# MLP up-projection reordered around two seven-product blocks, with the other column groups worked between the block products

A Trainium2 kernel in Tile, reviewed for correctness before it was run.

## The reference

~~~python
import jax, jax.numpy as jnp
from jax import lax
import numpy as np
D_MODEL = 1024
BATCH = 1
SEQ = 256
DEPTH = 2
POOL_WINDOWS = (2, 4, 8, 16)
POOL_GROUPS = len(POOL_WINDOWS)
POOL_GROUP_DIM = D_MODEL // POOL_GROUPS
POOL_WIDTH = POOL_GROUPS * POOL_GROUP_DIM
ATTN_GROUPS = ((128, 1), (512, 4), (2048, 16))
HEADS_PER_GROUP = 4
N_HEADS = HEADS_PER_GROUP * len(ATTN_GROUPS)
HEAD_DIM = D_MODEL // 8
ATTN_WIDTH = N_HEADS * HEAD_DIM
ATTN_OUT = HEADS_PER_GROUP * HEAD_DIM
Q_BLOCK = 64
NEG_INF = -1e30
N_BUCKETS = 32
MAX_DISTANCE = 1024
D_FF = ((8 * D_MODEL // 3 + 255) // 256) * 256
CONV_WIDTH = 3
EPS = 1e-6
SPLITS = [int(s) for s in np.cumsum([POOL_WIDTH, ATTN_WIDTH, ATTN_WIDTH, ATTN_WIDTH, D_MODEL])]
IN_WIDTH = POOL_WIDTH + 3 * ATTN_WIDTH + 2 * D_MODEL
kernel_name = "hybrid_pool_dilated_attn_convffn_encoder"
def _rmsnorm(x, g):
    xf = x.astype(jnp.float32)
    y = xf * lax.rsqrt(jnp.mean(xf * xf, axis=-1, keepdims=True) + EPS)
    return (y * g.astype(jnp.float32)).astype(x.dtype)
def _t5_buckets(rel):
    n = -rel
    half = N_BUCKETS // 2
    ret = (n < 0).astype(np.int32) * half
    n = np.abs(n)
    max_exact = half // 2
    large = max_exact + (np.log(np.maximum(n, 1) / max_exact)
                         / np.log(MAX_DISTANCE / max_exact) * (half - max_exact)).astype(np.int32)
    large = np.minimum(large, half - 1)
    return (ret + np.where(n < max_exact, n, large)).astype(np.int32)
def _centred_mean(u, window):
    S = u.shape[1]
    c = jnp.pad(jnp.cumsum(u.astype(jnp.float32), axis=1), ((0, 0), (1, 0), (0, 0)))
    i = np.arange(S)
    lo = np.clip(i - window // 2, 0, S)
    hi = np.clip(i - window // 2 + window, 0, S)
    count = (hi - lo).astype(np.float32)
    return ((c[:, hi] - c[:, lo]) / count[None, :, None]).astype(u.dtype)
def _dilated_group(q, k, v, bias, window, dilation):
    B, S, H, Dh = q.shape
    half = window // (2 * dilation)
    offs = dilation * np.arange(-half, half + 1)
    pad = half * dilation
    k_pad = jnp.pad(k, ((0, 0), (pad, pad), (0, 0), (0, 0)))
    v_pad = jnp.pad(v, ((0, 0), (pad, pad), (0, 0), (0, 0)))
    t = np.arange(Q_BLOCK)
    scale = HEAD_DIM ** -0.5
    def block(q0):
        pos = q0 + t[:, None] + offs[None, :]
        valid = (pos >= 0) & (pos < S)
        idx = pos + pad
        kb = jnp.take(k_pad, idx, axis=1)
        vb = jnp.take(v_pad, idx, axis=1)
        qb = lax.dynamic_slice_in_dim(q, q0, Q_BLOCK, axis=1)
        logits = jnp.einsum('bqhd,bqkhd->bhqk', qb, kb,
                            preferred_element_type=jnp.float32) * scale
        logits = logits + bias.astype(jnp.float32)[None, :, None, :]
        logits = jnp.where(valid[None, None], logits, NEG_INF)
        lse = jax.nn.logsumexp(logits, axis=-1)
        p = jnp.exp(logits - lse[..., None]).astype(vb.dtype)
        o = jnp.einsum('bhqk,bqkhd->bqhd', p, vb)
        return o, lse
    starts = jnp.arange(S // Q_BLOCK, dtype=jnp.int32) * Q_BLOCK
    o, lse = lax.map(block, starts)
    o = o.transpose(1, 0, 2, 3, 4).reshape(B, S, H, Dh)
    lse = lse.transpose(1, 0, 3, 2).reshape(B, S, H)
    return o, lse
def _token_mixer(xn, w_in, w_pool, pool_scale, w_a, w_b, w_o, rel_bias):
    B, S, _ = xn.shape
    u, q, k, v, g_pool, g_attn = jnp.split(xn @ w_in, SPLITS, axis=-1)
    ug = u.reshape(B, S, POOL_GROUPS, POOL_GROUP_DIM)
    pooled = jnp.stack([_centred_mean(ug[:, :, gi], w) for gi, w in enumerate(POOL_WINDOWS)], axis=2) - ug
    pool_out = jnp.einsum('bsgc,gcd->bsgd', pooled, w_pool).reshape(B, S, POOL_WIDTH) * pool_scale
    q = q.reshape(B, S, N_HEADS, HEAD_DIM)
    k = k.reshape(B, S, N_HEADS, HEAD_DIM)
    v = v.reshape(B, S, N_HEADS, HEAD_DIM)
    outs, lses = [], []
    for gi, (window, dilation) in enumerate(ATTN_GROUPS):
        hs = slice(gi * HEADS_PER_GROUP, (gi + 1) * HEADS_PER_GROUP)
        half = window // (2 * dilation)
        buckets = _t5_buckets(dilation * np.arange(-half, half + 1))
        bias = rel_bias[buckets][:, hs].T
        o_g, lse_g = _dilated_group(q[:, :, hs], k[:, :, hs], v[:, :, hs], bias, window, dilation)
        outs.append(o_g)
        lses.append(lse_g)
    wts = jax.nn.softmax(jnp.stack(lses, axis=0), axis=0)
    attn = jnp.einsum('gbsh,gbshd->bshd', wts, jnp.stack(outs, axis=0).astype(jnp.float32))
    attn_out = attn.astype(xn.dtype).reshape(B, S, ATTN_OUT)
    merged = jax.nn.sigmoid(g_pool) * (pool_out @ w_a) + jax.nn.sigmoid(g_attn) * (attn_out @ w_b)
    return merged @ w_o
def _conv_ffn(xn, w_up, conv_w, conv_b, w_down):
    a, gval = jnp.split(xn @ w_up, 2, axis=-1)
    a = lax.conv_general_dilated(a, conv_w[:, None, :], window_strides=(1,),
                                 padding=((CONV_WIDTH // 2, CONV_WIDTH // 2),),
                                 dimension_numbers=('NWC', 'WIO', 'NWC'),
                                 feature_group_count=D_FF) + conv_b
    return (jax.nn.gelu(a) * gval) @ w_down
def setup_inputs(seed: int = 0) -> dict:
    key = jax.random.key(seed)
    ks = jax.random.split(key, 16)
    f32 = jnp.float32
    def nrm(k, shape, scale):
        return jax.random.normal(k, shape, f32) * scale
    return {
        "x": nrm(ks[0], (BATCH, SEQ, D_MODEL), 1.0),
        "w_in": nrm(ks[1], (DEPTH, D_MODEL, IN_WIDTH), D_MODEL ** -0.5),
        "w_pool": nrm(ks[2], (DEPTH, POOL_GROUPS, POOL_GROUP_DIM, POOL_GROUP_DIM), POOL_GROUP_DIM ** -0.5),
        "pool_scale": 1.0 + nrm(ks[3], (DEPTH, POOL_WIDTH), 0.02),
        "w_a": nrm(ks[4], (DEPTH, POOL_WIDTH, D_MODEL), POOL_WIDTH ** -0.5),
        "w_b": nrm(ks[5], (DEPTH, ATTN_OUT, D_MODEL), ATTN_OUT ** -0.5),
        "w_o": nrm(ks[6], (DEPTH, D_MODEL, D_MODEL), D_MODEL ** -0.5),
        "norm1": 1.0 + nrm(ks[7], (DEPTH, D_MODEL), 0.02),
        "norm2": 1.0 + nrm(ks[8], (DEPTH, D_MODEL), 0.02),
        "w_up": nrm(ks[9], (DEPTH, D_MODEL, 2 * D_FF), D_MODEL ** -0.5),
        "conv_w": nrm(ks[10], (DEPTH, CONV_WIDTH, D_FF), CONV_WIDTH ** -0.5),
        "conv_b": nrm(ks[11], (DEPTH, D_FF), 0.01),
        "w_down": nrm(ks[12], (DEPTH, D_FF, D_MODEL), D_FF ** -0.5),
        "rel_bias": nrm(ks[13], (N_BUCKETS, N_HEADS), 0.2),
        "norm_f": 1.0 + nrm(ks[14], (D_MODEL,), 0.02),
    }
def reference(x, w_in, w_pool, pool_scale, w_a, w_b, w_o, norm1, norm2,
              w_up, conv_w, conv_b, w_down, rel_bias, norm_f):
    h = x
    for layer in range(DEPTH):
        h = h + _token_mixer(_rmsnorm(h, norm1[layer]), w_in[layer], w_pool[layer], pool_scale[layer],
                             w_a[layer], w_b[layer], w_o[layer], rel_bias)
        h = h + _conv_ffn(_rmsnorm(h, norm2[layer]), w_up[layer], conv_w[layer], conv_b[layer], w_down[layer])
    return _rmsnorm(h, norm_f)
_drawn_inputs = setup_inputs
def setup_inputs(seed=0):
    import zlib
    import numpy as np
    out = dict(_drawn_inputs(seed))
    spreads = {}
    factors = {'pool_scale': 4.464,
     'norm1': 3.899,
     'norm2': 2.82,
     'conv_b': 8.0,
     'rel_bias': 3.55,
     'norm_f': 2.887}
    for name, (base, spread) in spreads.items():
        noise = np.random.default_rng([zlib.crc32(name.encode()), seed]).standard_normal(out[name].shape)
        drawn = base * np.exp(spread * noise) if base else spread * noise
        out[name] = __import__('jax').numpy.asarray(drawn.astype(out[name].dtype))
    for name, factor in factors.items():
        out[name] = (out[name] * factor).astype(out[name].dtype)
    return out
~~~

## The kernel before

This version passed the check below.

Parts that the change does not touch are left out, as marked.

~~~python
from contextlib import ExitStack
import numpy as np
import concourse.bass as bass
import concourse.tile as tile
from concourse import mybir
from concourse._compat import with_exitstack
from concourse.masks import make_identity
F32 = mybir.dt.float32
F32R = mybir.dt.float32r
AF = mybir.ActivationFunctionType
ALU = mybir.AluOpType
AX = mybir.AxisListType
P = 128
D = 1024
S = 256
DEPTH = 2
KD = D // P
HD = 128
HPG = 4
NG = 3
NH = HPG * NG
AW = NH * HD
DFF = 2816
NF = DFF // P
EPS = 1e-6
NEG = -(2.0**100)
WINDOWS = (2, 4, 8, 16)
PAD = 8
C_Q, C_K, C_V, C_GP, C_GA = 1024, 1024 + AW, 1024 + 2 * AW, 1024 + 3 * AW, 2048 + 3 * AW
NT = 5
WARM = ((P,) * 6, (P,))
POOLS = {("q", 1): (2, 2), ("k", 1): (0, 2)}
GROUPS = (("u", 1), ("u", 0), ("q", 0), ("k", 0), ("q", 2), ("k", 2), ("q", 1), ("k", 1))
NQ = NF // 4
MLP_GROUPS = (
    ("g", 0), ("a", 1), ("g", 1), ("a", 2), ("g", 2), ("w", 3), ("b", 20), ("a", 4), ("g", 4),
    ("d", 8), ("d", 12), ("d", 16), ("d", 20),
)
PAIR_PLACES = (
    (11, 14), (14, 16), (19, 22), (21, 23), (46, 48), (49, 51), (52, 54), (55, 57), (60, 62), (63, 65), (58, 60),
)
BLOCK = (
    ("11", 0), ("11", 1), "d", "d", ("T1", 0), ("T1", 1), "d", "d", ("22", 0), ("22", 1), "d", "d",
    ("T2", 0), ("T2", 1), "d", "d", ("T3", 0), ("T3", 1), ("21", 0), ("21", 1), ("T4", 0), ("T4", 1),
)
VALUES = {
# ... lines 47 to 52 left out
SUMS = {"22": "T2", "T2": "T3", "21": "T4"}
HALVES = (slice(0, 512), slice(512, D))
SEGMENTS = (HALVES, (slice(0, 512), slice(512, 768), slice(768, D)))
# ... lines 56 to 93 left out
class Weights:
    RAW, SLOTS, LOOK = 3, 6, 3
    def __init__(self, tc, pool, idle, small):
        self.tc, self.nc, self.pool, self.idle, self.small = tc, tc.nc, pool, idle, small
        self.loads, self.pieces = [], []
        self.n_loaded, self.n_split, self.n_got = 0, 0, 0
        self.raw, self.split = {}, {}
        self.live = set()
        self.behind, self.later = (), []
        self.last, self.rests = [None, None], {}
        self.at_once, self.between, self.two = [], [], True
        self.loads_behind = {}
        self.n_scaled, self.gains = 0, None
        self.by_hand, self.held_back = 0, []
        self.sums = {}
        self.slots = [pool.tile([P, self.SLOTS, 1024], F32R, tag=tag, name=tag) for tag in ("wh", "wl")]
        self.freed = {slot: slot - self.SLOTS for slot in range(self.SLOTS)}
        self.slot_of, self.n_freed = {}, 0
    def add(self, src, shape, cuts, tag=None):
# ... lines 113 to 116 left out
        whole = [lambda t: t] + [False] * (len(cuts) - 1)
        return [(n, cut, c_shape, w) for (cut, c_shape), w in zip(cuts, whole)]
    def use(self, pieces, slots=()):
        slots = list(slots) + [None] * len(pieces)
        self.pieces += [p + (slot,) for p, slot in zip(pieces, slots)]
    def ahead(self, i):
        upto = min(n for n, *_ in self.pieces[i : i + 3])
        n = self.RAW
        while n and upto < len(self.loads):
            n -= self.loads[upto][2] is None
            upto += 1
        return upto
    def load(self, upto):
        while self.n_loaded < min(upto, len(self.loads)):
            src, shape, tag = self.loads[self.n_loaded]
            name = f"raw{self.n_loaded}"
            if tag is None:
                t = self.pool.tile([P, *shape], F32, tag="raw", bufs=self.RAW, name=name)
            elif tag == "gain":
                t = self.small.tile([P, *shape], F32, tag=tag, bufs=1, name=name)
            else:
                t = self.idle.tile([P, *shape], F32, tag=tag, name=name)
            held = self.loads_behind.get(self.n_loaded)
            with self.tc.issue_after(held.ins) if held and not self.by_hand else ExitStack():
                if isinstance(src, list):
                    for g, part in enumerate(src):
# ... lines 143 to 152 left out
    def load_by(self, n, first=None):
        src, shape, tag = self.loads[self.n_loaded]
        t = self.pool.tile([P, *shape], F32, tag="raw", bufs=self.RAW, name=f"raw{self.n_loaded}")
# ... lines 156 to 214 left out
    def open_next(self, count=1):
        nc, i = self.nc, self.n_split
        n, cut, shape, whole, slot = self.pieces[i]
        if slot is None:
# ... lines 219 to 227 left out
            if count == 2:
# ... lines 229 to 237 left out
                def make_both(n):
                    self.last[n] = inst = both(n)
                    return inst
                return [(lambda: make_both(0), lambda: make_both(1))]
            h, l = self.split[i]
        else:
            tag, part, of = (*slot, 0, 1)[:3]
            if part == 0:
                self.shared = self.idle.tile([P, of, 2, *shape], F32R, tag=tag, name=f"{tag}{i}")
# ... lines 247 to 250 left out
        if i >= self.n_scaled:
            def make(n):
                if n == 0:
                    inst = nc.scalar.copy(out=h, in_=src)
                else:
                    inst = self.rests[i] = nc.vector.tensor_sub(out=l, in0=src, in1=h.bitcast(F32))
                self.last[n] = inst
                return inst
            return [(lambda: make(0), lambda: make(1))]
        def scaled(j):
            k = (i * shape[0] + j) % KD
# ... lines 262 to 270 left out
        return [scaled(j) for j in range(shape[0])]
    def get(self):
        i = self.n_got
        self.n_got += 1
# ... lines 275 to 284 left out
def encoder(ctx, tc, x, w_in, w_pool, pool_scale, w_a, w_b, w_o, norm1, norm2, w_up, conv_w,
            conv_b, w_down, rel_bias, norm_f, onehot, edges, out):
    nc = tc.nc
    const = ctx.enter_context(tc.tile_pool(name="const", bufs=1))
    wpool = ctx.enter_context(tc.tile_pool(name="weights", bufs=1))
    big = ctx.enter_context(tc.tile_pool(name="big", bufs=1))
    sm = ctx.enter_context(tc.tile_pool(name="small", bufs=2))
    acc = ctx.enter_context(tc.tile_pool(name="acc", bufs=4, space=bass.MemoryType.PSUM))
    mmp = ctx.enter_context(tc.tile_pool(name="mmp", bufs=4, space=bass.MemoryType.PSUM))
    dram = ctx.enter_context(tc.tile_pool(name="dram", bufs=1, space=bass.MemoryType.DRAM))
    W = Weights(tc, wpool, big, sm)
    def rows(w, r0, n=2, c0=0, width=1024, tag=None, pieces=2):
        src = w[r0 : r0 + n * P, c0 : c0 + width].rearrange("(k p) c -> p k c", p=P)
        h = n // pieces
        return W.add(
            src, (n, width), [((lambda t, j=j: t[:, j * h : (j + 1) * h, :]), (h, width)) for j in range(pieces)],
            tag,
        )
    def of_both(w, r0, c0):
        src = w[r0 : r0 + 512].rearrange("(k p) (g f) -> p k g f", p=P, g=2)[:, :, :, c0 : c0 + 256]
        return W.add(
            [src[:, :, g] for g in range(2)], (4, 512), [((lambda t, j=j: t[:, 2 * j : 2 * j + 2, :]), (2, 512)) for j in range(2)]
        )
    def quadrant(w, k, c0, tag=None):
        return rows(w, k * 512, 4, c0, 512, tag)
    def use_block(units, made, first):
        made = dict(made)
        made.update(T1=made["12"], T2=made["12"], T3=made["11"], T4=made["12"])
        terms = {"T1": ("12", "11"), "T2": ("22", "12"), "T3": ("12", "11"), "T4": ("21", "12")}
        def raw(name, j):
            return W.raw[made[name][0][0]][:, 2 * j : 2 * j + 2]
        def whole(name):
            return W.raw[made[name][0][0]]
        def sum_later(i, name):
            def make():
                one, other = terms[name]
                nc.vector.tensor_sub(out=whole(name), in0=whole(one), in1=whole(other))
            W.sums[i] = make
        sum_later(len(W.pieces) + first + 1, "T1")
        behind = [u for u in units if len(u) > 2]
        for unit in units:
            if len(unit) > 2:
                W.use([unit])
                behind = behind[1:] or behind
                continue
            name, j = unit
            if j and name in SUMS:
                sum_later(len(W.pieces), SUMS[name])
            if name in ("22", "21"):
                W.use([made[name][j]])
            else:
                W.use([(
                    behind[0][0], lambda t, name=name, j=j: raw(name, j), (2, 512),
                    False if j else lambda t, name=name: whole(name),
                )])
    def first_quadrants(w, n):
        return {
            "11": quadrant(w, 0, DFF + n * 512, "ybig"), "12": quadrant(w, 0, n * 512, "at2"),
        }
    def block(w, down, n, made):
        made = dict(made)
        d = rows(down, 0) + rows(down, 2 * P)
        made["22"] = quadrant(w, 1, n * 512)
        d += rows(down, 4 * P) + rows(down, 6 * P)
        made["21"] = quadrant(w, 1, DFF + n * 512)
        d = iter(d)
        use_block([next(d) if unit == "d" else unit for unit in BLOCK], made, -2)
    def queries(l, kind, n, between=None):
        c0 = {"u": 0, "q": C_Q, "k": C_K}[kind] + n * 512
        pieces = rows(w_in[l], 0, 4, c0, 512)
        if (kind, n) in POOLS:
            g, at = POOLS[kind, n]
            pieces[at:at] = W.add(
                w_pool[l, g : g + 2].rearrange("g (k p) c -> p (g k) c", p=P), (4, 256),
                [((lambda t: t), (4, 256))], "gain",
            )
        if between:
            between()
        return pieces + rows(w_in[l], 512, 4, c0, 512)
    def values(l):
        made, units = {}, []
        c1, c2 = C_V + 512, C_V + 1024
        loads = {
            ("u", 1): lambda: made.update(
                {"11": quadrant(w_in[l], 0, c1, "q1"), "12": quadrant(w_in[l], 0, c2, "k1")}
            ),
            ("u", 0): lambda: made.update({"22": quadrant(w_in[l], 1, c2)}),
            ("k", 0): lambda: None,
        }
        for group, order in VALUES.items():
            pieces = queries(l, *group, loads.get(group))
            if group == ("q", 0):
                made["21"] = quadrant(w_in[l], 1, c1)
            units += [pieces[u] if isinstance(u, int) else u for u in order]
        use_block(units, made, 2)
    first_up = []
    for l in range(DEPTH):
        for g in range(NG if l == 0 else 1):
            c0 = C_V + g * 512
            slots = (("m2", 0, 2), ("m2", 1, 2), ("ybig",), ("at2",)) if g == 0 else ()
            for j in range(2):
                tag = "k1" if l == 0 and g == 1 and j == 0 else None
                W.use(rows(w_in[l], j * 512, 4, c0, 512, tag), slots[2 * j : 2 * j + 2])
        if l == 0:
            W.n_scaled = len(W.pieces)
        if l:
            values(l)
        for kind, n in GROUPS:
            if l == 0 or (kind, n) not in VALUES:
                W.use(queries(l, kind, n))
        for c in (0, 512):
            for w, c0 in ((w_in[l], C_GP), (w_a[l], 0)):
                W.use(rows(w, 0, 4, c0 + c, 512) + rows(w, 512, 4, c0 + c, 512))
        for c in (0, 512):
            W.use(rows(w_in[l], 0, 4, C_GA + c, 512) + rows(w_in[l], 512, 4, C_GA + c, 512))
            W.use(rows(w_b[l], 0, 4, c, 512))
        up = rows(w_up[l], 0, 4, 0, 512, "k1")
        for c in range(4):
            W.use(rows(w_o[l], c * 256))
        first_up.append(len(W.pieces))
        W.use(up + rows(w_up[l], 512, 4, 0, 512), (("v1",), ("ybig",), ("at2",)))
        for kind, n in MLP_GROUPS:
            if (kind, n) == ("a", 2):
                corner = first_quadrants(w_up[l], 3)
            if kind == "w":
                block(w_up[l], w_down[l], n, corner)
            elif kind == "b":
                for j in range(2):
                    W.use(of_both(w_up[l], j * 512, n * P))
            elif kind == "d":
                for f in range(n, min(n + 4, NF), 2):
                    W.use(rows(w_down[l], f * P))
            else:
                for j in range(2):
                    W.use(rows(w_up[l], j * 512, 4, (kind == "g") * DFF + n * 512, 512))
    h = const.tile([P, 2, D], F32, name="h")
    xv = x[0].rearrange("(m t) d -> m t d", t=2)
    def gain(src):
        g = sm.tile([P, D], F32, tag="gain", bufs=1, name="gain")
        nc.sync.dma_start(out=g, in_=src.partition_broadcast(P))
        return g
    ident = const.tile([P, P], F32, name="ident")
    mhalf = const.tile([P, 1], F32, name="mhalf")
    gcol = const.tile([P, KD], F32, name="gcol")
    def begin():
        rows8 = sm.tile([KD, P], F32, tag="gain", bufs=1, name="grows")
        parts = [W.load_by(4, nc.scalar), W.load_by(4)]
        def part_of_x(queue, t, cc):
            queue.dma_start(out=h[:, t, cc], in_=xv[:, t, cc])
        nc.sync.dma_start(out=rows8, in_=norm1[0].rearrange("(k p) -> k p", p=P))
        for t, queue in ((1, nc.scalar), (0, nc.sync)):
            part_of_x(queue, t, slice(0, 256))
        for k in range(0, KD, 2):
            if k:
                part_of_x(nc.sync, slice(0, 2), slice(k * P, (k + 2) * P))
            for _ in range(2):
                next(parts[k // 4])
        W.load(4)
        ones = nc.const_aps.tensor(1.0, (P, P), F32)
        make_identity(nc, ident)
        nc.vector.memset(mhalf, -0.5)
        ps = mmp.tile([P, P], F32, tag="mm", name="warm_ps")
        warm(ps, ones, WARM[0])
        def gains():
            gp = mmp.tile([P, P], F32, tag="mm", name="gain_ps")
# ... lines 450 to 455 left out
    prm = const.tile([P, DEPTH, 96], F32, name="prm")
    hps = const.tile([P, DEPTH, 8], F32, name="hps")
    edge = const.tile([P, 4, 16], F32, name="edge")
    def load_params():
        nc.sync.dma_start(out=edge.rearrange("p a b -> p (a b)"), in_=edges[0].partition_broadcast(P))
        rows = []
        for l in range(DEPTH):
            rowst = sm.tile([96, P], F32, tag="s", name="prow")
# ... lines 464 to 467 left out
        def turn(l):
            pt = mmp.tile([P, 512], F32, tag="mm", name="prm_ps")
            nc.tensor.transpose(pt[:, :96], rows[l], ident[:96, :96])
            nc.vector.tensor_copy(prm[:, l, :], pt[:, :96])
            nc.vector.tensor_scalar_mul(hps[:, l, :], prm[:, l, 88:96], 0.5)
        return turn
    bt = const.tile([P, 2, NT * P], F32, name="bt")
    kept_bias = []
    def build_bias():
        rbt = sm.tile([HPG, NG, 32], F32, tag="rb", bufs=1, name="rbt")
        fsb = big.tile([HPG, NT, 256], F32, tag="m2", name="fsb")
# ... lines 479 to 493 left out
        fsb = fsb.rearrange("p a b -> p (a b)")
        yield
        fd = dram.tile([1, HPG * NT * 256], F32, name="fd")
        nc.sync.dma_start(out=fd[0].rearrange("(h e) -> h e", h=HPG), in_=fsb)
        kept_bias.append(fd)
        yield
        load_bias(0)
        yield
    def load_bias(first, queue=nc.sync):
        fd = kept_bias[0]
# ... lines 504 to 513 left out
    class Norm:
        def __init__(self, fin, ahead=None):
            self.fin, self.ahead = fin, ahead
            self.xn = big.tile([P, 2, D], F32, tag="xn", name="xn")
            self.ss = [sm.tile([P, 4], F32, tag="ss", name="ss") for _ in range(2)]
        def add(self, t, n, cc, ps=None):
# ... lines 520 to 523 left out
            junk = sm.tile([P, 512], F32, tag="s", name="junk")
# ... lines 525 to 534 left out
            if cc.stop == D:
                r = sm.tile([P, 1], F32, tag="rstd", name="rstd")
# ... lines 537 to 544 left out
    def to_channels(x2, psum, g, whole=None):
        tag = "acc" if psum is acc else "mm"
        def fin(t, r, xn):
# ... lines 548 to 553 left out
            for n in range(2):
                pt = psum.tile([P, 4, P], F32, tag=tag, name="xt_ps")
# ... lines 556 to 577 left out
    class LastNorm(Norm):
        def add(self, t, n, cc, ps):
# ... lines 580 to 582 left out
            junk = sm.tile([P, 512], F32, tag="s", name="junk")
# ... lines 584 to 586 left out
            r, r0, w, a = (
                sm.tile([P, 1], F32, tag=tag, name="rstd") for tag in ("rstd", "rz", "nm", "z")
# ... lines 589 to 623 left out
    def halves(a):
        return a.rearrange("p (t m) -> p t m", t=2)
    def row_mm(ps, ah, al, wh, wl, first, last, on):
        nc.tensor.matmul(ps, ah, wh, start=first, stop=False, skip_group_check=on)
        nc.tensor.matmul(ps, ah, wl, start=False, stop=False, skip_group_check=on)
        nc.tensor.matmul(ps, al, wh, start=False, stop=last, skip_group_check=on)
    def residual_mm(parts, n, done, hold=4, fill=None, whole=False):
        ps = [[acc.tile([P, 512], F32, tag="acc", name="res_ps") for _ in range(2)] for _ in range(2)]
# ... lines 632 to 650 left out
        if whole:
            cc = SEGMENTS[1][-1]
            rest = mmp.tile([P, D - cc.start], F32, tag="mm", name="res2_ps")
# ... lines 654 to 656 left out
        for t in range(2):
            for m, cc in enumerate(SEGMENTS[t]):
                c, c0 = divmod(cc.start, 512)
                res = ps[t][c][:, c0 : c0 + cc.stop - cc.start]
                if c0:
                    if whole:
                        res = rest
                    else:
                        add_to_h(t, cc, res)
                        res = mmp.tile([P, cc.stop - cc.start], F32, tag="mm", name="res2_ps")
# ... lines 667 to 689 left out
    def v_tile():
        return acc.tile([P, 512], F32, tag="acc", name="v_ps")
    def v_sum(ps, x2, t, n, piece, last=3):
        _, (wh, wl) = piece
        passes = [(0, wh, 0), (0, wl, 0), (1, wh, 0), (0, wh, 1), (0, wl, 1), (1, wh, 1)]
# ... lines 695 to 699 left out
    def by_tokens(x2, n, at_once=1, then=None, ps=None, begin=0, end=None):
        if ps is None:
            ps = [mmp.tile([P, 512], F32, tag="mm", name="t_ps") for _ in range(2)]
# ... lines 703 to 712 left out
    def to_chunks(rows, y, z, parts):
        nc.vector.transpose(out=y.rearrange("p q c j -> p c q j"), in_=rows)
        d = dram.tile([P, 4, P], F32, tag="turned", bufs=4, name="turned")
        nc.sync.dma_start(out=d, in_=y.rearrange("p q c j -> p q (c j)"))
        def reads():
            for q in range(4):
# ... lines 719 to 721 left out
                )
        def make():
            hi, lo = (p.rearrange("p c (a j) -> p a c j", a=4) for p in parts)
            nc.scalar.copy(out=hi, in_=z)
            return nc.vector.tensor_sub(out=lo, in0=z, in1=hi.bitcast(F32))
        return reads, make
    def cross(rows, y, z, name, but=1, after=None):
        with tc.issue_after(after.ins) if after and not W.by_hand else ExitStack():
            for t in range(2):
# ... lines 731 to 734 left out
    def send(y, z, name, but=1):
        d = dram.tile([2 * P, 4, P], F32, tag=name, bufs=2, name=name)
# ... lines 737 to 752 left out
    def sum_x(xf):
# ... lines 754 to 758 left out
        s = big.tile([P, 2, 2, 2, 4, P], F32R, tag="m2", name="sx")
# ... lines 760 to 764 left out
    BANK_OF = {"11": "p", "T1": "t", "22": "t", "T2": "q", "21": "p", "T3": "q", "T4": "q"}
# ... lines 766 to 791 left out
    def two_parts(tag, name):
        return big.tile([P, KD, 2, 2, P], F32R, tag=tag, name=name)
    def begin_values_of_x():
        gains, more = begin()
        W.gains = gcol
        raw_x = [
            big.tile([P, KD, 2, P], F32R, tag=tag, name=name) for tag, name in (("xn", "xuh"), ("q1", "xul"))
        ]
        xuh, xul = raw_x
        ss = [sm.tile([P, 4], F32, tag="ss", name="ss") for _ in range(2)]
        rs = [sm.tile([P, 1], F32, tag="rstd", name="rstd") for _ in range(2)]
        def turn_x(ts, c0, n):
            ks = slice(c0, c0 + n)
            pt = mmp.tile([P, n, len(ts), P], F32, tag="mm", name="xt_ps")
# ... lines 806 to 817 left out
        def square(t, n):
            cc = HALVES[n]
            junk = sm.tile([P, 512], F32, tag="p", bufs=3, name="junk")
# ... lines 821 to 828 left out
        fs = [big.tile([P, 4, 2, P], F32, tag=tag, name="xu") for tag in ("q0", "k0")]
# ... lines 830 to 905 left out
    def first_values(rs, raw_x, fs, whole, turn_params, done, keep_values):
        xuh, xul = raw_x
        x2 = two_parts("x", "x2")
        rows = mmp.tile([P, 2, P], F32, tag="mm", name="r_ps")
# ... lines 910 to 957 left out
    for l in range(DEPTH):
        vh = big.tile([P, 2, 512], F32R, tag="v0", name="vh")
        vl = big.tile([P, 2, 512], F32R, tag="gates", name="vl")
        def rows_of_values():
            return big.tile([P, 2, 2 * 512], F32, tag="v1", name="v")
# ... lines 963 to 1003 left out
        way = big.tile([P, 2, 2, 4, 4, 32], F32, tag="at2", name="way")
        def keys_and_queries():
            kz = big.tile([P, 2, 2 * 4, 4, 32], F32, tag="k1", name="kz")
            z_of.update({("k", n): kz[:, n - 1] for n in (1, 2)})
            return kz, big.tile([P, NH - HPG, 2, P], F32, tag="q1", name="q")
# ... lines 1009 to 1011 left out
        pl2 = {
            j: big.tile([P, KD // 2, 2, 2, P], F32R, tag=tag, name="pl2")
# ... lines 1014 to 1016 left out
        z_of.update({
            (kind, 0): big.tile([P, 2 * 4, 4, 32], F32, tag=tag, name=tag)
# ... lines 1019 to 1022 left out
        def fetch(*some):
            for gi in some:
                u = sm.tile([P, 2, S + 2 * PAD], F32, tag="u", name="u")
# ... lines 1026 to 1033 left out
        def pool_up(gi):
# ... lines 1035 to 1037 left out
            while sh < w:
                nxt = sm.tile([P, 2, S + 2 * PAD], F32, tag="us", name="us")
# ... lines 1040 to 1054 left out
            pd = sm.tile([P, 2, S], F32, tag="us", name="pd")
# ... lines 1056 to 1066 left out
        def pool_out():
            for j in (1, 0):
# ... lines 1069 to 1071 left out
                for gg in range(2):
                    ps = [mmp.tile([P, 2, S], F32, tag="mm", name="pool_ps") for _ in range(2)]
# ... lines 1074 to 1081 left out
                    po = [sm.tile([P, 2, P], F32, tag="u", name="po") for _ in range(2)]
# ... lines 1083 to 1100 left out
        def part(kind):
            both = big.tile(
# ... lines 1103 to 1142 left out
        def scores(hh):
            (qh, ql), (kh, kl) = (first_parts[kind] for kind in "qk")
            for t in range(2):
                ps = acc.tile([P, 512], F32, tag="acc", name="s_ps")
# ... lines 1147 to 1157 left out
                s = sm.tile([P, 512], F32, tag="s", name="s")
                nm = sm.tile([P, 1], F32, tag="nm", name="nm")
# ... lines 1160 to 1165 left out
            for t in range(2):
                s, nm = probs[hh, t]
                z = sm.tile([P, 1], F32, tag="z", name="z")
                p = sm.tile([P, 512], F32, tag="p", bufs=3, name="p")
# ... lines 1170 to 1172 left out
            rzs = [sm.tile([P, 1], F32, tag="rz", name="rz") for _ in range(2)]
# ... lines 1174 to 1177 left out
            y = sm.tile([P, 2, 4, 4, 32], F32, tag="gain", bufs=1, name="turning")
            cross(ps, y, turned_z[hh % 2], "turning")
        def turn(hh):
            z = turned_z[hh % 2]
            pth = sm.tile([P, 2, 2, P], F32R, tag="pth", bufs=1, name="pth")
            ptl = sm.tile([P, 2, 2, P], F32R, tag="us", name="ptl")
# ... lines 1184 to 1187 left out
        def weigh(hh):
            pth, ptl, pt = ptiles[hh]
            ps = acc.tile([P, 2, P], F32, tag="acc", name="o_ps")
# ... lines 1191 to 1207 left out
        def keep_gated(n):
            th, ps = gated.pop(n)
            if n == 0:
                gated["pa"] = big.tile([P, 2, D], F32, tag="xn", name="pa")
# ... lines 1212 to 1232 left out
        def step():
            place = next(places)
            for f, *n in steps.pop(place, ()):
                f(*n)
            if place == 1:
                turned_z.extend(
                    big.tile([P, 2 * 4, 4, 32], F32, tag=tag, name="turned_p") for tag in ("q0", "k0")
                )
        with tc.manual_schedule():
            W.by_hand = 1
            if l:
                bank, products_of = halves_of_block(x2, s_of_x, v_tile)
            def copy_out(t, k, name):
                nc.scalar.copy(out=v[:, t, HALVES[k]], in_=bank(name))
            def add_to_values(t):
                nc.vector.tensor_add(out=v[:, t, 512:], in0=bank("q"), in1=v[:, t, 512:])
            after = {
                "11": lambda: nc.scalar.copy(out=bank("q"), in_=bank("p")),
                "T1": lambda: copy_out(1, 1, "t"), "22": lambda: copy_out(0, 1, "t"),
# ... lines 1252 to 1254 left out
            for kind, n in GROUPS:
                W.two = n != 1 or kind == "u"
                if l and (kind, n) not in VALUES and not z_of.get(("k", 2)):
                    kz, q = keys_and_queries()
                ps = None
                for unit in VALUES.get((kind, n), range(4)) if l else range(4):
                    if not isinstance(unit, int):
                        name, j = unit
                        products_of(name, j)
                        if j:
                            (W.between if name in ("T2", "T3") else W.at_once).append(after[name])
                        continue
                    i = unit
                    ps = by_tokens(x2, 4, ps=ps, begin=i, end=i + 1)
                    W.run_between()
                    if i == 3:
                        cross(ps, way[:, 0], z_of.get((kind, n), passing), "crossing")
                    visit(kind, n, i)
            W.bring_back()
# ... lines 1274 to 1276 left out
            for n in range(2):
                ps = by_tokens(x2, 4, then=step)
                th = [sm.tile([P, 512], F32, tag="u", name="th") for _ in range(2)]
                for t in range(2):
                    nc.scalar.activation(th[t], ps[t], AF.Tanh, scale=0.5)
                if n == 0:
                    at2 = big.tile([P, HPG, 2, 2, P], F32R, tag="at2", name="at2")
                gated[n] = th, by_tokens(po2, 4, then=step)
            keep_gated(1)
            pa = gated["pa"]
            assert not steps
            g2 = gain(norm2[l])
            m2 = big.tile([P, 2, KD, 2, P], F32R, tag="m2", name="m2")
            mh, ml = m2[:, 0], m2[:, 1]
            first = None
            for n, cc in enumerate(HALVES):
                ps = None
                for i in range(4):
                    ps = by_tokens(x2, 4, ps=ps, begin=i, end=i + 1)
                    if n and i in (0, 3):
                        for part in first:
                            part[i // 3]()
                th = big.tile([P, 2, 512], F32, tag="gates", name="gates")
                for t in range(2):
                    nc.scalar.activation(th[:, t], ps[t], AF.Tanh, scale=0.5)
                ps = by_tokens(at2, 2, 2)
                ks = slice(4 * n, 4 * n + 4)
                y = big.tile([P, 2, 4, 4, 32], F32, tag=("q0", "k0")[n], name="turned")
                z = big.tile([P, 2, 4, 4, 32], F32, tag=("q1", "v0")[n], name="merged")
# ... lines 1306 to 1321 left out
            for i in range(4):
                next(attended)
                if i >= 2:
                    made = first[i - 2][1]()
        W.by_hand = 0
        x2 = two_parts("x", "x2")
        xf = big.tile([P, 2, 2, 4, P], F32, tag="q1", name="xf")
        norm = Norm(to_channels(x2, acc, g2, xf))
        entry = []
        def begin_mlp():
            ps, held = v_tile(), [W.get() for _ in range(4)]
            for n in range(3):
                v_sum(ps, x2, 0, n, held[n])
            entry.extend((held, ps))
            return lambda: v_sum(ps, x2, 0, 3, held[3])
        late.update(norm=norm, fill=begin_mlp)
        run(attended)
        W.two = True
        g1 = gain(norm1[l + 1] if l + 1 < DEPTH else norm_f)
        acts = {}
        zg = big.tile([P, 2, 8, 4, 32], F32, tag="v1", name="zg")
        zga = big.tile([P, 2, 8, 4, 32], F32, tag="xn", name="zga")
        z_of = {(kind, n): z[:, n % 2] for kind, z in (("g", zg), ("a", zga)) for n in range(NQ)}
        def branch(kind, f, count=1):
            n, c = divmod(f, 4)
            z, c = (z_of[kind, n], c) if n < NQ else (z_of["b", 4 * NQ], c + 2 * (kind == "g"))
            return z[:, :, c : c + count].rearrange("p (t a) c j -> p c t a j", t=2)
        def to_z(ps, kind, n, *when):
            if kind == "b":
                z_of[kind, n] = big.tile([P, 8, 4, 32], F32, tag="gates", name="zb")
            y = big.tile([P, 2, 4, 4, 32], F32, tag="v0", name="crossing")
            cross(ps, y, z_of[kind, n], "crossing", *when)
        held, ps0 = entry
        ps1 = v_tile()
        for n in range(4):
            v_sum(ps1, x2, 1, n, held[n])
        for i, _ in held:
            W.free(i)
        to_z((ps0, ps1), "a", 0, 2, W.behind[1])
        s_of_x = sum_x(xf)
        acth, actl = (
            [
                big.tile([P, n, 2, P], F32R, tag=f"{tag}{j}", name=f"act{tag}{j}")
# ... lines 1365 to 1368 left out
        def steps_up(f):
            t = {}
            def row(j, c):
                k = j * NF + f + c
                return prm[:, l, k : k + 1]
            def fetch_up():
                for name, tag in (("a0", "u"), ("y", "s"), ("a2", "us")):
                    t[name] = sm.tile([P, 2, S], F32, tag=tag, name=name)
# ... lines 1377 to 1390 left out
            def gate():
                g = t["g"] = sm.tile([P, 2, 2, P], F32, tag="p", bufs=3, name="g")
# ... lines 1393 to 1403 left out
            return fetch_up, neighbours, activate, gate, keep_up
        between, behind, by_scalar = {}, {}, []
        for f, (p1, p3) in zip(range(0, NF, 2), PAIR_PLACES):
            fetch_up, neighbours, activate, gate, keep_up = steps_up(f)
            for at, p, rank, step in (
                (behind, p1, 2, fetch_up), (between, p1 + 1, 1, neighbours), (behind, p1 + 1, 1, activate),
                (between, p3, 0, gate), (behind, p3, 0, keep_up),
            ):
                at.setdefault(p, []).append((rank, f, step))
        def at_place(p, make, *first):
            W.at_once = [step for step in first if step in by_scalar]
            first = [step for step in first if step not in by_scalar]
            W.between = [*first, *(step for _, _, step in sorted(between.pop(p, ()), key=lambda x: x[:2]))]
            r = make()
            W.run_between()
            for _, _, step in sorted(behind.pop(p, ()), key=lambda x: x[:2]):
# ... lines 1420 to 1423 left out
        def begin_values():
            ps, held = v_tile(), [W.get() for _ in range(4)]
            for n in range(3):
                v_sum(ps, x2, 0, n, held[n])
            begun.extend((held, ps))
            return lambda: v_sum(ps, x2, 0, 3, held[3])
        down = residual_mm(
            lambda k: acts[k], NF, lambda *a: late["norm"].add(*a),
            fill=begin_values if l + 1 < DEPTH else None, whole=(l + 1 == DEPTH),
        )
        ps = by_tokens(x2, 4)
        to_z(ps, "g", 0, 0, W.last[1])
        def block_units(n):
            kept = {}
            bank, products = halves_of_block(
                x2, s_of_x, lambda: mmp.tile([P, 512], F32, tag="mm", name="t_ps")
            )
            def turn(kind, t, rows):
                if t == 0:
                    kept["y"] = big.tile([P, 2, 4, 4, 32], F32, tag="v0", name="crossing")
                to_blocks(rows, kept["y"][:, t])
                if t == 1:
                    send(kept["y"], z_of[kind, n], "crossing")
            def keep_first():
                nc.scalar.copy(out=bank("q"), in_=bank("p"))
            def keep_fifth():
                kept["m"] = big.tile([P, 2, 512], F32, tag="gates", name="kept")
                nc.scalar.copy(out=kept["m"][:, 1], in_=bank("t"))
            def keep_both():
                nc.scalar.copy(out=kept["m"][:, 0], in_=bank("t"))
            def add(t):
                m = kept["m"][:, t]
                nc.vector.tensor_add(out=m, in0=bank("q"), in1=m)
                turn("a", t, m)
            by_scalar.extend((keep_first, keep_fifth, keep_both))
            after = {
                "11": (keep_first,), "T1": (keep_fifth,), "22": (keep_both,), "T2": (lambda: add(0),),
                "T3": (lambda: add(1),), "T4": (lambda: turn("g", 0, bank("p")), lambda: turn("g", 1, bank("q"))),
            }
            for unit in BLOCK:
                if unit == "d":
                    yield lambda: next(down), ()
                else:
                    name, j = unit
                    yield lambda: products(name, j), after.get(name, ()) if j else ()
        with tc.manual_schedule():
            W.by_hand = 1
            place, turn = 8, ()
            for kind, n in MLP_GROUPS[1:]:
                W.two = (kind, n) not in MLP_GROUPS[-2:]
                ps = None
                if kind == "w":
                    for make, after in block_units(n):
                        at_place(place, make, *turn)
                        place, turn = place + 1, after
                    continue
                for i in range(4):
                    if not between and not behind:
                        break
                    if kind == "d":
                        at_place(place, lambda: next(down), *turn)
                    else:
                        ps = at_place(place, lambda: by_tokens(x2, 4, ps=ps, begin=i, end=i + 1), *turn)
                    turn = ()
                    place += 1
                if kind != "d":
                    turn = (lambda ps=ps, kind=kind, n=n: to_z(ps, kind, n),)
            if l + 1 == DEPTH:
                r0 = sm.tile([P, 1], F32, tag="z", name="z")
                nc.scalar.activation(r0, nc.const_aps.tensor(1.0, (P, 1), F32), AF.Abs_reciprocal_sqrt)
        W.by_hand = 0
        if l + 1 < DEPTH:
            x2 = two_parts("x", "x2")
            xf = big.tile([P, 2, 2, 4, P], F32, tag="v1", name="xf")
            late["norm"] = Norm(to_channels(x2, mmp, g1, xf))
        else:
            late["norm"] = LastNorm(store, g1)
        run(down)
_INS = ['x', 'w_in', 'w_pool', 'pool_scale', 'w_a', 'w_b', 'w_o', 'norm1', 'norm2', 'w_up', 'conv_w',
        'conv_b', 'w_down', 'rel_bias', 'norm_f']
_OUTS = [((1, S, D), 'float32')]
def kernel(**inputs):
# ... lines 1506 to 1512 left out
    for name, a in given.items():
        arrays[f"in_{name}_dram"] = a
        args.append(
            nc.dram_tensor(f"in_{name}_dram", a.shape, mybir.dt.from_np(a.dtype), kind="ExternalInput").ap()
        )
    for i, (shape, dtype) in enumerate(_OUTS):
        dt = mybir.dt.from_np(np.dtype(dtype))
        args.append(nc.dram_tensor(f"out_{i}_dram", shape, dt, kind="ExternalOutput").ap())
# ... lines 1521 to 1526 left out
~~~

## The change

The MLP up-projection now computes two pairs of column groups, 1 and 3, with the seven-product block scheme instead of only pair 3. This saves matmul passes. The pieces of groups g2 and b fill the gaps of the first block, and the first eight down-projection steps fill the gaps of the second, so that raw weight loads and their splits have time. Quadrant loads, the places of the conv and gate steps, the holder of the kept block sums and the load of the next gain are moved to fit the new order.

~~~diff
--- before.py
+++ after.py
@@ -32,13 +32,13 @@
 POOLS = {("q", 1): (2, 2), ("k", 1): (0, 2)}
 GROUPS = (("u", 1), ("u", 0), ("q", 0), ("k", 0), ("q", 2), ("k", 2), ("q", 1), ("k", 1))
 NQ = NF // 4
 MLP_GROUPS = (
-    ("g", 0), ("a", 1), ("g", 1), ("a", 2), ("g", 2), ("w", 3), ("b", 20), ("a", 4), ("g", 4),
-    ("d", 8), ("d", 12), ("d", 16), ("d", 20),
+    ("g", 0), ("a", 2), ("w", 1), ("a", 4), ("w", 3), ("g", 4), ("d", 8), ("d", 12), ("d", 16), ("d", 20),
 )
+BETWEEN = {1: (("g", 2), ("b", 4 * NQ)), 3: (("d", 0), ("d", 4))}
 PAIR_PLACES = (
-    (11, 14), (14, 16), (19, 22), (21, 23), (46, 48), (49, 51), (52, 54), (55, 57), (60, 62), (63, 65), (58, 60),
+    (9, 13), (11, 15), (35, 38), (41, 45), (22, 25), (26, 29), (60, 64), (61, 66), (63, 68), (66, 69), (69, 71),
 )
 BLOCK = (
     ("11", 0), ("11", 1), "d", "d", ("T1", 0), ("T1", 1), "d", "d", ("22", 0), ("22", 1), "d", "d",
     ("T2", 0), ("T2", 1), "d", "d", ("T3", 0), ("T3", 1), ("21", 0), ("21", 1), ("T4", 0), ("T4", 1),
@@ -336,20 +336,25 @@
                 W.use([(
                     behind[0][0], lambda t, name=name, j=j: raw(name, j), (2, 512),
                     False if j else lambda t, name=name: whole(name),
                 )])
-    def first_quadrants(w, n):
-        return {
-            "11": quadrant(w, 0, DFF + n * 512, "ybig"), "12": quadrant(w, 0, n * 512, "at2"),
-        }
+    def halves_of(w, down, kind, n):
+        def load(j):
+            if kind == "d":
+                return rows(down, (n + 2 * j) * P)
+            if kind == "b":
+                return of_both(w, j * 512, n * P)
+            return rows(w, j * 512, 4, (kind == "g") * DFF + n * 512, 512)
+        return load
     def block(w, down, n, made):
         made = dict(made)
-        d = rows(down, 0) + rows(down, 2 * P)
+        first, last = (halves_of(w, down, *group) for group in BETWEEN[n])
+        d = first(0) + first(1)
         made["22"] = quadrant(w, 1, n * 512)
-        d += rows(down, 4 * P) + rows(down, 6 * P)
+        d += last(0) + last(1)
         made["21"] = quadrant(w, 1, DFF + n * 512)
         d = iter(d)
-        use_block([next(d) if unit == "d" else unit for unit in BLOCK], made, -2)
+        use_block([next(d) if unit == "d" else unit for unit in BLOCK], made, 2)
     def queries(l, kind, n, between=None):
         c0 = {"u": 0, "q": C_Q, "k": C_K}[kind] + n * 512
         pieces = rows(w_in[l], 0, 4, c0, 512)
         if (kind, n) in POOLS:
@@ -402,22 +407,20 @@
         for c in range(4):
             W.use(rows(w_o[l], c * 256))
         first_up.append(len(W.pieces))
         W.use(up + rows(w_up[l], 512, 4, 0, 512), (("v1",), ("ybig",), ("at2",)))
-        for kind, n in MLP_GROUPS:
-            if (kind, n) == ("a", 2):
-                corner = first_quadrants(w_up[l], 3)
+        corner = {}
+        for (kind, n), (kind2, n2) in zip(MLP_GROUPS, MLP_GROUPS[1:] + (("", 0),)):
             if kind == "w":
                 block(w_up[l], w_down[l], n, corner)
-            elif kind == "b":
-                for j in range(2):
-                    W.use(of_both(w_up[l], j * 512, n * P))
-            elif kind == "d":
-                for f in range(n, min(n + 4, NF), 2):
-                    W.use(rows(w_down[l], f * P))
-            else:
-                for j in range(2):
-                    W.use(rows(w_up[l], j * 512, 4, (kind == "g") * DFF + n * 512, 512))
+                continue
+            load, pieces = halves_of(w_up[l], w_down[l], kind, n), []
+            for j in range(1 if n == 4 * NQ and kind == "d" else 2):
+                pieces += load(j)
+                if kind2 == "w":
+                    name, tag, c0 = (("11", "ybig", DFF), ("12", "at2", 0))[j]
+                    corner[name] = quadrant(w_up[l], 0, c0 + n2 * 512, tag)
+            W.use(pieces)
     h = const.tile([P, 2, D], F32, name="h")
     xv = x[0].rearrange("(m t) d -> m t d", t=2)
     def gain(src):
         g = sm.tile([P, D], F32, tag="gain", bufs=1, name="gain")
@@ -1336,9 +1339,8 @@
             return lambda: v_sum(ps, x2, 0, 3, held[3])
         late.update(norm=norm, fill=begin_mlp)
         run(attended)
         W.two = True
-        g1 = gain(norm1[l + 1] if l + 1 < DEPTH else norm_f)
         acts = {}
         zg = big.tile([P, 2, 8, 4, 32], F32, tag="v1", name="zg")
         zga = big.tile([P, 2, 8, 4, 32], F32, tag="xn", name="zga")
         z_of = {(kind, n): z[:, n % 2] for kind, z in (("g", zg), ("a", zga)) for n in range(NQ)}
@@ -1435,10 +1437,11 @@
         to_z(ps, "g", 0, 0, W.last[1])
         def block_units(n):
             kept = {}
             bank, products = halves_of_block(
-                x2, s_of_x, lambda: mmp.tile([P, 512], F32, tag="mm", name="t_ps")
-            )
+                x2, s_of_x, v_tile if n == 1 else lambda: mmp.tile([P, 512], F32, tag="mm", name="t_ps")
+            )
+            between = iter([(*group, i) for group in BETWEEN[n] for i in range(4)])
             def turn(kind, t, rows):
                 if t == 0:
                     kept["y"] = big.tile([P, 2, 4, 4, 32], F32, tag="v0", name="crossing")
                 to_blocks(rows, kept["y"][:, t])
@@ -1446,9 +1449,9 @@
                     send(kept["y"], z_of[kind, n], "crossing")
             def keep_first():
                 nc.scalar.copy(out=bank("q"), in_=bank("p"))
             def keep_fifth():
-                kept["m"] = big.tile([P, 2, 512], F32, tag="gates", name="kept")
+                kept["m"] = sm.tile([P, 2, 512], F32, tag="gain", bufs=1, name="kept")
                 nc.scalar.copy(out=kept["m"][:, 1], in_=bank("t"))
             def keep_both():
                 nc.scalar.copy(out=kept["m"][:, 0], in_=bank("t"))
             def add(t):
@@ -1461,34 +1464,32 @@
                 "T3": (lambda: add(1),), "T4": (lambda: turn("g", 0, bank("p")), lambda: turn("g", 1, bank("q"))),
             }
             for unit in BLOCK:
                 if unit == "d":
-                    yield lambda: next(down), ()
+                    yield piece_of(*next(between))
                 else:
                     name, j = unit
                     yield lambda: products(name, j), after.get(name, ()) if j else ()
+        sums_of = {}
+        def piece_of(kind, n, i):
+            if kind == "d":
+                return lambda: next(down), ()
+            def make():
+                sums_of[kind, n] = by_tokens(x2, 4, ps=sums_of.get((kind, n)), begin=i, end=i + 1)
+            return make, (lambda: to_z(sums_of[kind, n], kind, n),) if i == 3 else ()
         with tc.manual_schedule():
             W.by_hand = 1
             place, turn = 8, ()
             for kind, n in MLP_GROUPS[1:]:
                 W.two = (kind, n) not in MLP_GROUPS[-2:]
-                ps = None
-                if kind == "w":
-                    for make, after in block_units(n):
-                        at_place(place, make, *turn)
-                        place, turn = place + 1, after
-                    continue
-                for i in range(4):
+                if (kind, n) == ("g", 4):
+                    g1 = gain(norm1[l + 1] if l + 1 < DEPTH else norm_f)
+                units = block_units(n) if kind == "w" else (piece_of(kind, n, i) for i in range(4))
+                for make, after in units:
                     if not between and not behind:
                         break
-                    if kind == "d":
-                        at_place(place, lambda: next(down), *turn)
-                    else:
-                        ps = at_place(place, lambda: by_tokens(x2, 4, ps=ps, begin=i, end=i + 1), *turn)
-                    turn = ()
-                    place += 1
-                if kind != "d":
-                    turn = (lambda ps=ps, kind=kind, n=n: to_z(ps, kind, n),)
+                    at_place(place, make, *turn)
+                    place, turn = place + 1, after
             if l + 1 == DEPTH:
                 r0 = sm.tile([P, 1], F32, tag="z", name="z")
                 nc.scalar.activation(r0, nc.const_aps.tensor(1.0, (P, 1), F32), AF.Abs_reciprocal_sqrt)
         W.by_hand = 0
~~~

## The check

The check is the build for the chip, then a run in the instruction-level simulator with its race detector on. The run must end, and the outputs must be finite and agree with the reference within bounds. The ways it can end:

A. it passes
B. a data race: two accesses to the same memory (SBUF, PSUM or DRAM) that nothing orders, a PSUM bank conflict among them
C. a semaphore race: a wait that different increments can meet, or an increment or clear that is not ordered with a wait and can change what the wait sees
D. deadlock or hang: instructions wait on each other for ever, whether the build finds the cycle, the simulator stops, or the run times out
E. NaN or inf turns up in an output or on the way
F. wrong values: finite, but they differ from the reference by more than the check allows
G. a read of memory that was never written or still holds another tile's data, or an access out of bounds
H. the build refuses the kernel: no space, an operand or instruction that the hardware rules do not allow, or a check of the builder such as low-precision accumulation
I. the chip stops the program with an error

## The review, before the run

Places in the new order: a2 takes 8–11, block w1 12–33, a4 34–37, block w3 38–59, g4 60–63, d8 64–67, d12 68–71.

**Weight order, safe.** `BLOCK` has eight "d" units. Each `BETWEEN` pair supplies eight pieces, queued in the order in which `piece_of(*next(between))` takes them. The `of_both` and column offsets are unchanged. Both quadrants of a block precede its own loads in `W.loads`.

**z halves, safe.**
- a0 is fetched at 9 and 11, before a2 lands at 12. g0 is gated at 13 and 15, before g2 at 20.
- a2 is fetched at 22 and 26, before a4 at 38.
- a1 is sent at 30 and fetched at 35 and 41, before a3 at 56. g1 is sent at 34 and gated at 38 and 45, before g3 at 60.
- g2 is gated at 25 and 29, before g4 at 64. `zb` lives from 28 to 71.

**Down steps, safe.** Chunk 4 is due at 48 and kept at 38. Chunk 6 is due at 52 and kept at 45. Chunk 12 is due at 68 and kept at 64. Chunk 20 comes after 71.

**PSUM, safe by count.** w1 takes its three banks from `acc`, and `down` opens its four accumulators only at 40. w3 takes three of the four `mm` banks, with no `by_tokens` inside it.

**"gain" and "gates", safe.** `kept` moves to "gain" because `zb` now holds "gates" during w3. Both are 1024 floats. `g1` is requested after w3's last use of `kept`, at 56.

**"v0", the place that deserves the least trust.** The pool `big` has `bufs=1`, and two users name their tile "crossing" with `tag="v0"`: `to_z`, and `turn` inside `block_units`. The block's tile is open for several places. `turn("a", 0, m)` allocates and writes its first half, while `turn("a", 1, m)` writes the second half and only then calls `send(kept["y"], …)`.

In w1:
- ("T2", 1) is unit 13, so `add(0)` runs at place 26 and writes half of `kept["y"]`.
- The last two "d" units, 14 and 15, are b's pieces 2 and 3, at places 26 and 27.
- b's piece 3 returns `lambda: to_z(sums_of[kind, n], kind, n)`, which runs at place 28. `to_z` makes a new "v0" tile, and `cross` fills it on the vector engine.
- ("T3", 1) is at 29, so `add(1)`, the second half of `kept["y"]` and its send come at 30.

The b tile's first write at 28 needs the single slot. That slot is free only after the send at 30. The vector work at 30 stands behind the write at 28 in the same queue, which the Trainium skill ("TensorE: Matmul & The Clock Gate") calls strict FIFO. The region is under `tc.manual_schedule()`, and `W.load` drops `issue_after` when `by_hand` is set, so written order is evidently issue order there. Nothing can lift place 30 over place 28, so this is a cycle.

Before the change only `next(down)` stood in these gaps, and it makes no crossing tile. In w3 that still holds. g2 in w1 is harmless, because its `to_z` at 20 precedes `kept["y"]`.

**Pair tiles, second doubt.** `a0`, `y` and `a2` use tags of two slots each. The pairs (60, 64), (61, 66) and (63, 68) put three in flight: `fetch_up` for f=16 comes at the end of 63, while the gate for f=12 comes at 64. No other visible tile can hold the activated value until its gate. The old places never had more than two in flight. This may be a second wait of the same kind, but the bodies are not shown.

**Numerics.** The terms and signs of the block are untouched. A second block adds some rounding, and group 3 already passed that way. Moving `first` from -2 to 2 matches the call in `values`.

The slot cycle should be found when the kernel is built, before any value is computed.

Chances: A 12%, B 1%, C 1%, D 79%, E 1%, F 2%, G 2%, H 2%, I 0%.

Forecast: D.

## The result

The version deadlocked.

~~~text
DeadlockException: Deadlock detected!
Tile raw78_3392 (needed by I-3393, InstDMACopy from kernel.py::145) is waiting for a slot of tag 'q1' of pool 'big' (bufs=1); all of that tag's slots are held by actq1_2250.
Tile raw79_3394 (needed by I-3395, InstDMACopy from kernel.py::145) is waiting for a slot of tag 'k1' of pool 'big' (bufs=1); all of that tag's slots are held by actk1_2252.
Tile crossing_2656 (needed by I-2657, InstStreamTranspose from kernel.py::737) is waiting for a slot of tag 'v0' of pool 'big' (bufs=1); all of that tag's slots are held by crossing_2614.
If the tiles on a line above must be live at the same time, raise bufs= for their tag or give some of them another tag.
  line 1522, in kernel: with tile.TileContext(nc) as tc:
~~~

## The repair

A later version passed the same check. Against the failing version:

~~~diff
--- before.py
+++ after.py
@@ -1451,23 +1451,26 @@
                 nc.scalar.copy(out=bank("q"), in_=bank("p"))
             def keep_fifth():
                 kept["m"] = sm.tile([P, 2, 512], F32, tag="gain", bufs=1, name="kept")
                 nc.scalar.copy(out=kept["m"][:, 1], in_=bank("t"))
             def keep_both():
                 nc.scalar.copy(out=kept["m"][:, 0], in_=bank("t"))
             def add(t):
                 m = kept["m"][:, t]
                 nc.vector.tensor_add(out=m, in0=bank("q"), in1=m)
-                turn("a", t, m)
+            def add_last():
+                add(1)
+                for t in range(2):
+                    turn("a", t, kept["m"][:, t])
             by_scalar.extend((keep_first, keep_fifth, keep_both))
             after = {
                 "11": (keep_first,), "T1": (keep_fifth,), "22": (keep_both,), "T2": (lambda: add(0),),
-                "T3": (lambda: add(1),), "T4": (lambda: turn("g", 0, bank("p")), lambda: turn("g", 1, bank("q"))),
+                "T3": (add_last,), "T4": (lambda: turn("g", 0, bank("p")), lambda: turn("g", 1, bank("q"))),
             }
             for unit in BLOCK:
                 if unit == "d":
                     yield piece_of(*next(between))
                 else:
                     name, j = unit
                     yield lambda: products(name, j), after.get(name, ()) if j else ()
         sums_of = {}
         def piece_of(kind, n, i):
~~~

## Which parts matter

Each of these was run through the same check:

- only the part of the repair at lines 1460 to 1460 (from `turn("a", t, m)`) of the failing version: read memory that it had not written, or went out of bounds ("RuntimeError: Attempt to read data for sbuf tensor zga_2205 (id: 207) accessed memory that's potentially conflicting with /   - xn_2034 (line 520, id: 191)")

## Why

Two users in the failing version take the one slot of tag "v0" in the pool `big` (`bufs=1`) under the name "crossing". One is `to_z`. The other is `turn` in `block_units`, which opened its tile with `turn("a", 0, …)` and closed it several places later, in `turn("a", 1, …)`, where `send(kept["y"], z_of[kind, n], "crossing")` stands.

The places can be counted out. Group a2 takes 8–11, and block 1 starts at 12. What a unit yields as `after` runs in the next place.

- ("T2", 1) is at 25, so `add(0)` runs at 26. It ends in `turn("a", 0, m)`, which makes the tile and writes its first half.
- Piece 3 of group b is the last "d" unit, at 27. Its `to_z` runs at 28, makes another "crossing" tile and transposes into it.
- ("T3", 1) is at 29, so `add(1)` runs at 30. It writes the second half of the first tile and sends it.

In code order the holder (26) comes first, then the waiter (28), then the instructions that would release the holder (30). The waiter needs the slot, and the slot is released only after place 30. Place 30 is vector work behind the transpose of place 28, and the region is under `tc.manual_schedule()`. Neither can go first.

The message fits. crossing_2614 holds, crossing_2656 waits, and the waiting instruction is an InstStreamTranspose. The layer can be told as well. A raw tile of tag 'q1' is asked for only in `values(l)`, called `if l:`, so raw78_3392 belongs to layer 1. Its number is above both crossings, so they belong to layer 0. Within layer 0 only block 1 has a `to_z` between the two halves: that of g2 comes at 20, before the block's tile exists, and block 3 has only down steps in its gaps.

The lines on 'q1' and 'k1' are followers. Those slots are held by the act tiles of layer 0, which the down steps read, and the down steps stand behind place 28. This is inferred; the bodies are not printed.

The change made the fault through `BETWEEN = {1: (("g", 2), ("b", 4 * NQ)), …}`. Before it, the gaps of the only block held `next(down)`, which makes no crossing tile.

In the repair, the removal of `turn("a", t, m)` from `add` ends the deadlock. The run of that part alone decides this: the build went through. That run then read `zga_2205` where bytes of `xn_2034` still lay, because the "a" rows of a block were no longer sent.

`add_last` and `"T3": (add_last,)` supply the missing send. Both halves are now turned in one place, 30, so the tile is opened, filled and sent with nothing between. The first half of the sum waits in `kept["m"]`, a tile with tag "gain", and no printed line asks for that tag between 26 and 30. The b group at 28 finds the slot free. This is a cure, not a silenced check.

`PAIR_PLACES`, the move of `kept` to "gain", the later `gain` load and the weight order are untouched by the repair, which passes, so none of them alone makes the failure.

Two things are not settled. Line 737 of the failing version (734 in the listing above, since the change adds three lines before it) lies in the left-out lines between the head of `cross` and `send`, so the two crossings are told apart by the count of places and not by the message. Whether a second slot for "v0" would have fitted is not run.

## On a chip

No program comes out of this build, so nothing reaches a chip. Had the same order been emitted with semaphores, VectorE would wait at the transpose of place 28 for work queued behind it and hang, since the Trainium skill ("TensorE: Matmul & The Clock Gate") calls its queue strict FIFO; this rests on that page and the code and was not run.

## The review in hindsight

The review named the cause and the letter. The deciding step was to place three events of one tag in order: half of `kept["y"]` at 26, `to_z` of group b at 28, the second half and the send at 30. It also saw why block 3 and group g2 are harmless, and that the old gaps held only `next(down)`.

One doubt did not come true. The review said of the pairs (60, 64), (61, 66) and (63, 68) that "No other visible tile can hold the activated value until its gate" and that this "may be a second wait of the same kind". The repaired version keeps these places and passes, so they form no cycle. The review did mark that the bodies were not shown, but the step from "three in flight" to a wait also needed the points where each of the two-slot tiles is first written and last read, which the visible code does not give.

The waits on 'q1' and 'k1' were not foreseen. They follow from the stall and were not needed for the forecast.

## What to carry to other kernels

When work is moved into the gaps of a longer sequence, list every tile that the sequence holds open across a gap, and check that the new work asks for no tag whose slots are all held by them. With one slot and a fixed issue order, a second first write between the first and last use of the holder is a cycle when the work that frees the holder is queued behind that write, even if each user is correct alone. Prefer to open, fill and release such a tile in one place, and keep partial results in a tile that the gap's work does not use.
